# A change to a kernel

A Trainium2 kernel in raw Bass. Each change is traced through the code before it is run; then its result is given, and at the end why.

## The inputs

From the reference program:

~~~python
D_MODEL = 2048
BATCH = 1
SEQ = 512
DEPTH = 1
HEAD_DIM = 64
N_Q_HEADS = 16
N_KV_HEADS = 4
Q_PER_KV = N_Q_HEADS // N_KV_HEADS
ATTN_WIDTH = N_Q_HEADS * HEAD_DIM
KV_WIDTH = N_KV_HEADS * HEAD_DIM
WINDOW = 128
BLOCK = 128
ROPE_THETA = 500000.0
ROT_DIM = HEAD_DIM // 4
CONV_WIDTH = D_MODEL // 2
CONV_K = 3
N_MEM = 256
X_HEADS = 4
X_HEAD_DIM = 128
X_WIDTH = X_HEADS * X_HEAD_DIM
D_FF = -(-8 * D_MODEL // (3 * 256)) * 256
IN_SIZES = (ATTN_WIDTH, KV_WIDTH, KV_WIDTH, CONV_WIDTH, CONV_WIDTH, CONV_WIDTH, D_MODEL, D_MODEL)
IN_WIDTH = sum(IN_SIZES)
EPS = 1e-6
kernel_name = "hybrid_swa_sink_shortconv_gated_merge"
_drawn_inputs = setup_inputs
def setup_inputs(seed: int = 0) -> dict:
    key = jax.random.key(seed)
    ks = jax.random.split(key, 20)
    f32 = jnp.float32
    def nrm(k, shape, scale):
        return jax.random.normal(k, shape, f32) * scale
    L, D = DEPTH, D_MODEL
    return {
        "x": nrm(ks[0], (BATCH, SEQ, D), 1.0),
        "mem": nrm(ks[1], (BATCH, N_MEM, D), 1.0),
        "g_mix": 1.0 + nrm(ks[2], (L, D), 0.02),
        "w_in": nrm(ks[3], (L, D, IN_WIDTH), D ** -0.5),
        "conv_w": nrm(ks[4], (L, CONV_K, CONV_WIDTH), CONV_K ** -0.5),
        "sinks": nrm(ks[5], (L, N_Q_HEADS), 0.5),
        "w_attn_o": nrm(ks[6], (L, ATTN_WIDTH, D), ATTN_WIDTH ** -0.5),
        "w_conv_o": nrm(ks[7], (L, CONV_WIDTH, D), CONV_WIDTH ** -0.5),
        "w_out": nrm(ks[8], (L, D, D), D ** -0.5),
        "g_xattn": 1.0 + nrm(ks[9], (L, D), 0.02),
        "g_mem": 1.0 + nrm(ks[10], (L, D), 0.02),
        "w_xq": nrm(ks[11], (L, D, X_WIDTH), D ** -0.5),
        "w_xkv": nrm(ks[12], (L, D, 2 * X_WIDTH), D ** -0.5),
        "w_xo": nrm(ks[13], (L, X_WIDTH, D), X_WIDTH ** -0.5),
        "g_ffn": 1.0 + nrm(ks[14], (L, D), 0.02),
        "w_gate_up": nrm(ks[15], (L, D, 2 * D_FF), D ** -0.5),
        "w_down": nrm(ks[16], (L, D_FF, D), D_FF ** -0.5),
        "g_final": 1.0 + nrm(ks[17], (D,), 0.02),
    }
def setup_inputs(seed=0):
    import zlib
    import numpy as np
    out = dict(_drawn_inputs(seed))
    spreads = {}
    factors = {'g_mix': 2.914,
     'sinks': 64.0,
     'g_xattn': 8.0,
     'g_mem': 8.0,
     'g_ffn': 14.119,
     'g_final': 7.987}
    for name, (base, spread) in spreads.items():
        noise = np.random.default_rng([zlib.crc32(name.encode()), seed]).standard_normal(out[name].shape)
        drawn = base * np.exp(spread * noise) if base else spread * noise
        out[name] = __import__('jax').numpy.asarray(drawn.astype(out[name].dtype))
    for name, factor in factors.items():
        out[name] = (out[name] * factor).astype(out[name].dtype)
    return out
~~~

## The kernel

This version passes the check below. Parts that the changes do not touch are left out, as marked.

~~~python
from contextlib import ExitStack
import numpy as np
import concourse.bass as bass
from concourse import mybir
F32 = mybir.dt.float32
F32R = mybir.dt.float32r
ACT = mybir.ActivationFunctionType
ALU = mybir.AluOpType
P = 128
D = 2048
SEQ = 512
NMEM = 256
KT = D // P
TT = SEQ // P
MT = NMEM // P
HD = 64
NQ = 16
NKV = 4
PAIRS = NQ // 2
ROT = HD // 4
HALF = ROT // 2
THETA = 500000.0
CONV = D // 2
CT = CONV // P
TAPS = 3
XH = 4
XHD = 128
FF = -(-8 * D // (3 * 256)) * 256
FG = FF // 512
EPS = 1e-6
NEG = -3.0e38
# ... lines 32 to 38 left out
B_QKV = 0
B_CONV = B_QKV + 3 * KT
B_MERGE = B_CONV + 6 * KT
MERGE_BLOCKS = 2 * KT + 2 * CT
B_WOUT = B_MERGE + 4 * MERGE_BLOCKS
B_XQ = B_WOUT + 4 * KT
B_XK = B_XQ + KT
B_XV = B_XK + KT
B_XO = B_XV + KT
B_G0 = B_XO + 4 * XH
B_U0 = B_G0 + KT
B_FFN = B_U0 + KT
FFN_BLOCKS = 3 * KT
B_LAST = B_FFN + (FG - 1) * FFN_BLOCKS
G_QKV = 0
G_CONV = 3
G_MERGE = 9
G_WOUT = G_MERGE + 16
G_XQ = G_WOUT + 4
G_XK = G_XQ + 1
G_XV = G_XK + 1
G_XO = G_XV + 1
G_G0 = G_XO + 4
G_U0 = G_G0 + 1
G_FFN = G_U0 + 1
G_LAST = G_FFN + 6 * (FG - 1)
RAW = 4
SPL = 4
XUNITS = XH * TT
UNITS = PAIRS * TT
def x_units(k):
    first = [(3 * max(b - 1, 0) + 1) // 2 for b in (k, k + 1)]
    return range(min(first[0], XUNITS), min(first[1], XUNITS)) if k >= 1 else range(0)
def rope_table():
    inv = (THETA ** (-np.arange(0, ROT, 2, dtype=np.float32) / np.float32(ROT))).astype(np.float32)
    ang = np.arange(SEQ, dtype=np.float32)[:, None] * inv[None, :]
    return np.concatenate([np.cos(ang), np.sin(ang)], axis=1).astype(np.float32)
def build(nc, x, mem, g_mix, w_in, conv_w, sinks, w_attn_o, w_conv_o, w_out, g_xattn, g_mem,
          w_xq, w_xkv, w_xo, g_ffn, w_gate_up, w_down, g_final, rope, out):
    with ExitStack() as ctx:
        def sem(name):
            return ctx.enter_context(nc.semaphore(name))
        KB = 1024
        base = -(-nc.sbuf_base // 32) * 32
        size = 200 * KB + 7552
        ctx.enter_context(nc.sbuf_tensor("arena", [P, size + base - nc.sbuf_base], mybir.dt.uint8))
        def at(name, off, shape, dt=F32):
            return nc.alloc_sbuf_tensor_at(name, shape, dt, offset=base + off)
# ... lines 87 to 107 left out
        mem_t = at("mem_t", 128 * KB, [P, KT, 2, NMEM], F32R)
        xo_t = at("xo_t", 128 * KB, [P, XH, 2, SEQ], F32R)
        xq_t = at("xq_t", 160 * KB, [P, XH, SEQ])
        kx = at("kx", 168 * KB, [P, XH, NMEM])
        vx = at("vx", 172 * KB, [P, MT, XH * XHD])
        px = at("px", 176 * KB, [P, XUNITS, NMEM])
        act_t = at("act_t", 144 * KB, [P, 4, 2, SEQ], F32R)
# ... lines 115 to 117 left out
        tile4 = at("tile4", 192 * KB, [P, 4, SEQ])
        pt_x = at("pt_x", 96 * KB, [P, XH, MT, SEQ])
        o = 200 * KB
        rbc = at("rbc", o, [P, SEQ]); o += 2 * KB
# ... lines 122 to 143 left out
        bank = [ctx.enter_context(nc.psum_tensor(f"bank{i}", [P, 512], F32)) for i in range(8)]
        A, B = bank[0:4], bank[4:8]
        def banks(g):
            if g < G_MERGE:
                return B if g >= G_CONV or g == 1 else A
            return A if g % 2 else B
# ... lines 150 to 228 left out
            def load(n0, per, i, c, w, row, col):
                n = n0 + c
                free = 2 * (n - RAW) + 2
                if i is None:
                    if n >= RAW:
                        sp.wait_ge(s_lo, free)
                    src = w[row:row + 256, col:col + 512].rearrange("(b p) n -> p b n", p=P)
                    sp.dma_start(raw[:, n % RAW, :, :], src).then_inc(s_raw[n % RAW], 16)
                else:
                    need = sp.to_reg(i * (2 * per) + free)
                    src = w[bass.ds(row, 256), bass.ds(col, 512)].rearrange("(b p) n -> p b n", p=P)
                    sp.dma_start(raw[:, n % RAW, :, :], src).wait_op(s_lo, need, "sem-ge").then_inc(s_raw[n % RAW], 16)
# ... lines 241 to 305 left out
        def _(pe):
            def wait_block(b0, per, i, k):
                pe.wait_ge(s_lo, b0 + k + 1 + (i * per if i is not None else 0))
# ... lines 309 to 322 left out
            def rows(bk, k, n, hi, lo, tiles, inc, wait_bank=None):
                s = k % SPL
                for j in range(tiles):
                    if k == 0 and wait_bank:
                        wait_bank(j)
                    c = slice(j * P, (j + 1) * P)
                    pe.matmul(bk[j][:, :], hi[:, c], w_hi[:, s, :], start=(k == 0), stop=False)
                    pe.matmul(bk[j][:, :], hi[:, c], w_lo[:, s, :], start=False, stop=False)
                    mm = pe.matmul(bk[j][:, :], lo[:, c], w_hi[:, s, :], start=False, stop=(k == n - 1))
                    if k == n - 1:
                        mm.then_inc(s_done, inc)
                if k < n - 1:
                    mm.then_inc(s_used, 1)
            def freed(g, per=0, i=None):
                return lambda j: pe.wait_ge(s_freed, 4 * (g - 2) + j + 1 + (i * per if i is not None else 0))
            def square_sums(bk, n):
                pe.wait_ge(s_sqa, n)
                for t in range(TT):
                    mm = pe.matmul(bk[:, t:t + 1], ssq[:, t * P:(t + 1) * P], ones[:, 0:1], start=True, stop=True)
                mm.then_inc(s_sum, 1)
            def broadcast_rstd(bk, n):
                pe.wait_ge(s_rcol, n)
                for t in range(TT):
                    mm = pe.matmul(bk[:, t * P:(t + 1) * P], rcol[:, t:t + 1].to_broadcast([P, P]), ident[:, :],
                                   start=True, stop=True)
                mm.then_inc(s_rT, 1)
# ... lines 349 to 364 left out
            def qkv_transposes(g, t):
                pe.wait_ge(s_stage, 4 * g + t + 1)
                src = stage[:, t, :, :].rearrange("p h d -> p (h d)") if g < 2 else kdup[:, t, :, :, :].rearrange("p h a d -> p (h a d)")
                for q in range(4):
                    mm = pe.transpose(banks(g)[t][:, q * P:(q + 1) * P], src[:, q * P:(q + 1) * P], ident[:, :])
                mm.then_inc(s_tr, 1)
# ... lines 371 to 385 left out
            def scores(u):
                p, n = divmod(u, TT)
                c0 = 0 if n else P
                pe.wait_ge(s_qkv, 12)
                if u:
                    pe.wait_ge(s_sm, u)
                for e in range(2):
                    r = slice(HD * e, HD * e + HD)
                    mm = pe.matmul((S0, S1)[e][:, c0:256], q_t[r, p, n * P:(n + 1) * P],
                                   k_t[r, p // 2, (n - 1) * P + c0:(n + 1) * P], start=True, stop=True)
                mm.then_inc(s_s, 1)
            def probs_transposes(u):
                n = u % TT
                pe.wait_ge(s_p, u + 1)
                if u:
                    pe.wait_ge(s_pts, u)
                else:
                    pe.wait_ge(s_qkv, 12)
                for c in range(0 if n else 1, 2):
                    for e in range(2):
                        mm = pe.transpose(PT[:, (2 * c + e) * P:(2 * c + e + 1) * P],
                                          probs[:, u % 3, e, c * P:(c + 1) * P], ident[:, :])
                mm.then_inc(s_pT, 1)
            def heads(u):
                p, n = divmod(u, TT)
                pe.wait_ge(s_pts, u + 1)
                if u:
                    pe.wait_ge(s_olo, u)
                for c in range(0 if n else 1, 2):
                    mm = pe.matmul(O[:, 0:256], v_d[:, n - 1 + c, p // 2, :, :].rearrange("p a d -> p (a d)"),
                                   pt_s[:, c, :, :].rearrange("p e q -> p (e q)"), start=(c == 0 or n == 0), stop=(c == 1))
                mm.then_inc(s_o, 1)
            for g in range(6):
                for k in range(KT):
                    wait_block(B_CONV + KT * g, 0, None, k)
                    if g == 0 and k == 0:
                        pe.wait_ge(s_qkv, 8)
                    def wb(j):
                        if g:
                            pe.wait_ge(s_freed, 4 * (G_CONV + g - 1) + j + 1)
                    columns(B, k, KT, h_hi[:, k, :], h_lo[:, k, :], wait_bank=wb)
                    if g == 0 and 6 <= k < 10:
                        qkv_transposes(2, k - 6)
                    slot = KT // 2 * g + k // 2
                    if k % 2 == 0:
                        if 0 <= slot - 11 < UNITS:
                            heads(slot - 11)
                    else:
                        if 0 <= slot - 7 < UNITS:
                            scores(slot - 7)
                        if 0 <= slot - 9 < UNITS:
                            probs_transposes(slot - 9)
            pe.wait_ge(s_olo, UNITS)
            with pe.Fori(0, 4) as i:
                b, g = B_MERGE, G_MERGE
                for kind in range(4):
                    n = KT if kind % 2 == 0 else CT
                    for k in range(n):
                        wait_block(b, MERGE_BLOCKS, i, k)
                        if kind % 2 == 0:
                            hi, lo = h_hi[:, k, :], h_lo[:, k, :]
                        else:
                            if kind == 1:
                                pe.wait_ge(s_clo, k + 1)
                            src = conv_t if kind == 1 else attn_t
                            hi, lo = src[:, k, 0, :], src[:, k, 1, :]
                        columns(banks(g), k, n, hi, lo, wait_bank=freed(g, 16, i))
                    b += n
                    g += 1
            with pe.Fori(0, 2) as i:
                for c in range(2):
                    for k in range(KT):
                        wait_block(B_WOUT + KT * c, 2 * KT, i, k)
                        pe.wait_ge(s_mlo, k + 1)
                        columns(banks(G_WOUT + c), k, KT, mrg_t[:, k, 0, :], mrg_t[:, k, 1, :],
                                wait_bank=freed(G_WOUT + c, 8, i))
            for k in range(KT):
                wait_block(B_XQ, 0, None, k)
                pe.wait_ge(s_hlo, k + 1)
                columns(banks(G_XQ), k, KT, h_hi[:, k, :], h_lo[:, k, :], wait_bank=freed(G_XQ))
                if k == 9:
                    square_sums(B[0], KT)
                if k == 12:
                    broadcast_rstd(B[0], 2)
                if 10 <= k < 14:
                    for m in range(2 * (k - 10), 2 * (k - 10) + 2):
                        kg, t = divmod(m, MT)
                        if m == 0:
                            pe.wait_ge(s_mn, MT)
                        if m >= 3:
                            pe.wait_ge(s_mtlo, m - 2)
                        for q in range(4):
                            mm = pe.transpose(B[1 + m % 3][:, q * P:(q + 1) * P],
                                              mem_n[:, t, (4 * kg + q) * P:(4 * kg + q + 1) * P], ident[:, :])
                        mm.then_inc(s_mT, 1)
            for k in range(KT):
                wait_block(B_XK, 0, None, k)
                if k == 0:
                    pe.wait_ge(s_mtlo, 8)
                    pe.wait_ge(s_rbc, 2)
                columns(banks(G_XK), k, KT, mem_t[:, k, 0, :], mem_t[:, k, 1, :], width=NMEM)
            def x_scores(u):
                h, t = divmod(u, TT)
                if u == 0:
                    pe.wait_ge(s_freed, 4 * G_XK + 4)
                if u >= 4:
                    pe.wait_ge(s_xe, u - 3)
                pe.matmul(B[u % 4][:, 0:NMEM], xq_t[:, h, t * P:(t + 1) * P], kx[:, h, :],
                          start=True, stop=True).then_inc(s_xs, 1)
            def x_transposes(h):
                for c in range(MT):
                    if h:
                        pe.wait_ge(s_xpt, 2 * (h - 1) + c + 1)
                    else:
                        pe.wait_ge(s_freed, 4 * G_XQ + 3 + c)
                    for t in range(TT):
                        pe.wait_ge(s_xp, TT * h + t + 1)
                        mm = pe.transpose(A[2 + c][:, t * P:(t + 1) * P], px[:, TT * h + t, c * P:(c + 1) * P], ident[:, :])
                    mm.then_inc(s_xpT, 1)
            for k in range(KT):
                wait_block(B_XV, 0, None, k)
                rows(banks(G_XV), k, KT, mem_t[:, k, 0, :], mem_t[:, k, 1, :], MT, 2, wait_bank=freed(G_XV))
                for u in x_units(k):
                    x_scores(u)
                for u in x_units(k - 3):
                    if u % TT == TT - 1:
                        x_transposes(u // TT)
            for h in range(XH):
                if h == 0:
                    pe.wait_ge(s_freed, 4 * G_XV + 4)
                pe.wait_ge(s_xpt, 2 * h + 2)
                for c in range(MT):
                    mm = pe.matmul(B[h][:, :], vx[:, c, h * XHD:(h + 1) * XHD], pt_x[:, h, c, :],
                                   start=(c == 0), stop=(c == MT - 1))
                mm.then_inc(s_xoo, 1)
            for c in range(4):
                for k in range(XH):
                    wait_block(B_XO + XH * c, 0, None, k)
                    pe.wait_ge(s_xolo, k + 1)
                    def wb(j):
                        if c == 0:
                            pe.wait_ge(s_xolo, j + 1)
                        if c >= 2:
                            pe.wait_ge(s_freed, 4 * (G_XO + c - 2) + j + 1)
                    columns(banks(G_XO + c), k, XH, xo_t[:, k, 0, :], xo_t[:, k, 1, :], wait_bank=wb)
            def hidden(g, b, per_g, per_b, i, norm=False):
                for k in range(KT):
                    wait_block(b, per_b, i, k)
                    if norm:
                        pe.wait_ge(s_hlo, KT + k + 1)
                    columns(banks(g), k, KT, h_hi[:, k, :], h_lo[:, k, :], wait_bank=freed(g, per_g, i))
                    if norm and k == 12:
                        square_sums(A[0], 2 * KT)
                    if norm and k == 14:
                        broadcast_rstd(A[0], 3)
            def down(g, b, alo, per_g, per_b, i):
                for c in range(4):
                    for k in range(4):
                        wait_block(b + 4 * c, per_b, i, k)
                        if c == 0:
                            pe.wait_ge(s_alo, alo + k + 1 + (i * 4 if i is not None else 0))
                        columns(banks(g + c), k, 4, act_t[:, k, 0, :], act_t[:, k, 1, :], wait_bank=freed(g + c, per_g, i))
            hidden(G_G0, B_G0, 0, 0, None, norm=True)
            pe.wait_ge(s_rbc, 3)
            hidden(G_U0, B_U0, 0, 0, None)
            with pe.Fori(0, FG - 1) as i:
                hidden(G_FFN, B_FFN, 24, FFN_BLOCKS, i)
                down(G_FFN + 1, B_FFN + KT, 0, 24, FFN_BLOCKS, i)
                hidden(G_FFN + 5, B_FFN + 2 * KT, 24, FFN_BLOCKS, i)
            down(G_LAST, B_LAST, 4 * (FG - 1), 0, 0, None)
            FB = banks(G_LAST)
            square_sums(FB[0], 3 * KT)
            for m in range(TT * 4):
                t, kg = divmod(m, 4)
                bk = bank[(m + 1) % 8] if FB is A else bank[(m + 5) % 8]
                if m >= 7:
                    pe.wait_ge(s_y, m - 7 if m > 7 else 1)
                if m == 7:
                    pe.wait_ge(s_rcol, 4)
                if m >= 8:
                    pe.wait_ge(s_y, m - 7)
                for q in range(4):
                    mm = pe.transpose(bk[:, q * P:(q + 1) * P], acc[:, 4 * kg + q, t * P:(t + 1) * P], ident[:, :])
                mm.then_inc(s_fT, 1)
        @block.scalar
        def _(act):
            def hi(b0, g, k, gain=None, per=0, gper=0, i=None):
                n = (b0 + k) // 2
                s = (b0 + k) % SPL
                if k % 2 == 0:
                    act.wait_ge(s_raw[n % RAW], 16 * (n // RAW + 1) + (i * (2 * per) if i is not None else 0))
                if k == SPL - 1 and g:
                    act.wait_ge(s_done, 4 * g + (i * (4 * gper) if i is not None else 0))
                elif b0 + k >= SPL:
                    before = g if k >= SPL else g - 1
                    act.wait_ge(s_used, b0 + k - SPL + 1 - before + (i * (per - gper) if i is not None else 0))
                sc = 1.0 if gain is None else gain[:, k:k + 1]
                nc.scalar.activation(w_hi[:, s, :], raw[:, n % RAW, (b0 + k) % 2, :], ACT.Copy, scale=sc).then_inc(s_hi, 1)
            def group(b0, g, n, gain=None, per=0, gper=0, i=None, after=None):
                for k in range(n):
                    hi(b0, g, k, gain, per, gper, i)
                    if after and n > 4 and 4 <= k < 8:
                        after(k - 4)
                if after and n <= 4:
                    for j in range(4):
                        after(j)
            for m in range(TT * 4):
                t, kg = divmod(m, 4)
                act.wait_ge(s_xT, m + 1)
                nc.scalar.activation(h_hi[:, 4 * kg:4 * kg + 4, t * P:(t + 1) * P],
                                     bank[m % 8][:, :].rearrange("p (k q) -> p k q", k=4), ACT.Copy).then_inc(s_xhi, 1)
                if m == 4:
                    act.wait_ge(s_parT, 1)
                    nc.scalar.activation(par[:, :], bank[7][:, 0:88], ACT.Copy).then_inc(s_par, 1)
                    act.wait_ge(s_par, 1)
            def root(n, dst, var):
                act.wait_ge(s_var, n)
                nc.scalar.activation(dst, var, ACT.Sqrt).then_inc(s_root, 1)
            def q_out(g, t):
                act.wait_ge(s_tr, 4 * g + t + 1)
                dst = q_t[:, 4 * g:4 * g + 4, t * P:(t + 1) * P] if g < 2 else k_t[:, :, t * P:(t + 1) * P]
                nc.scalar.activation(dst, banks(g)[t][:, :].rearrange("p (k q) -> p k q", k=4), ACT.Copy).then_inc(s_qkv, 1)
            for g in range(3):
                for k in range(KT):
                    hi(B_QKV + KT * g, G_QKV + g, k, gmix)
                    if g == 0 and 4 <= k < 8:
                        if k > 4:
                            act.wait_ge(s_ssx, k - 4)
                        nc.scalar.activation(x_sq[:, :], x_nat[:, k - 4, :], ACT.Square,
                                             accum_out=ssx[:, k - 4:k - 3]).then_inc(s_ssx, 1)
# ... lines 616 to 619 left out
            def exps(u):
                r, n = u % 3, u % TT
                s, c0 = st_a[:, u % 4], 0 if n else P
                act.wait_ge(s_sm, u + 1)
                for e in range(2):
                    nc.scalar.activation(probs[:, r, e, c0:256], probs[:, r, e, c0:256], ACT.Exp, bias=s[:, 1, e:e + 1],
                                         accum_out=s[:, 2, e:e + 1])
                nc.scalar.activation(s[:, 3, :], s[:, 4, :], ACT.Exp).then_inc(s_e, 1)
            def probs_out(u):
                act.wait_ge(s_pT, u + 1)
                if u:
                    act.wait_ge(s_o, u)
                c0 = 0 if u % TT else 1
                nc.scalar.activation(pt_s[:, c0:2, :, :].rearrange("p c e q -> p (c e q)"),
                                     PT_[:, 256 * c0:512], ACT.Copy).then_inc(s_pts, 1)
            def heads_hi(u):
                p, n = divmod(u, TT)
                act.wait_ge(s_o, u + 1)
                for e in range(2):
                    r = slice(HD * e, HD * e + HD)
                    last = nc.scalar.activation(attn_t[r, p, 0, n * P:(n + 1) * P], O_[r, e * P:(e + 1) * P], ACT.Copy)
                last.then_inc(s_ohi, 1)
            PT_, O_ = A[2], A[3]
            for g in range(6):
                for k in range(KT):
                    hi(B_CONV + KT * g, G_CONV + g, k, gmix)
                    if g == 0 and 10 <= k < 14:
                        q_out(2, k - 10)
                    if g == 3 and 8 <= k < 12:
                        act.wait_ge(s_freed, 4 * (G_CONV + 2) + k - 7)
                        nc.scalar.activation(conv_t[:, k - 8, 0, :], tile4[:, k - 8, :], ACT.Copy).then_inc(s_chi, 1)
                    if k % 2:
                        slot = KT // 2 * g + k // 2
                        if 0 <= slot - 12 < UNITS:
                            heads_hi(slot - 12)
                        if 0 <= slot - 11 < UNITS:
                            probs_out(slot - 11)
                        if 0 <= slot - 8 < UNITS:
                            exps(slot - 8)
            def conv_hi(j):
                act.wait_ge(s_freed, 4 * (G_CONV + 5) + j + 1)
                nc.scalar.activation(conv_t[:, 4 + j, 0, :], tile4[:, j, :], ACT.Copy).then_inc(s_chi, 1)
            def gate(g, func, gper=0, i=None):
                def f(j):
                    act.wait_ge(s_freed, 4 * g + j + 1 + (i * (4 * gper) if i is not None else 0))
                    nc.scalar.activation(tile4[:, j, :], tile4[:, j, :], func).then_inc(s_gate, 1)
                return f
            def merged_hi(k):
                if k == 0:
                    act.wait_ge(s_done, 4 * (G_MERGE + 13) + 4)
                if k == 8:
                    act.wait_ge(s_done, 4 * (G_MERGE + 15) + 4)
                if k >= 8:
                    act.wait_ge(s_mg, k + 1)
                nc.scalar.activation(mrg_t[:, k, 0, :], acc[:, k, :], ACT.Copy).then_inc(s_mhi, 1)
            M, G, MB = B_MERGE, G_MERGE, MERGE_BLOCKS
            group(M, G, KT, gmix, after=conv_hi)
            with act.Fori(0, 3) as i:
                group(M + KT, G + 1, CT, None, MB, 4, i, gate(G, ACT.Sigmoid, 4, i))
                group(M + KT + CT, G + 2, KT, gmix, MB, 4, i)
                group(M + 2 * KT + CT, G + 3, CT, None, MB, 4, i, gate(G + 2, ACT.Sigmoid, 4, i))
                group(M + MB, G + 4, KT, gmix, MB, 4, i)
            M += 3 * MB
            G += 12
            group(M + KT, G + 1, CT, after=gate(G, ACT.Sigmoid))
            act.wait_ge(s_mg, 8)
            for k in range(KT):
                hi(M + KT + CT, G + 2, k, gmix)
                if k >= 8:
                    merged_hi(k - 8)
            group(M + 2 * KT + CT, G + 3, CT, after=gate(G + 2, ACT.Sigmoid))
            def h_part(t, src):
                act.wait_ge(s_hs, t + 1)
                nc.scalar.activation(h_hi[:, t % KT, :], src, ACT.Copy).then_inc(s_hhi, 1)
            def square(t, src, dst):
                if t % KT >= 4:
                    act.wait_ge(s_sqa, t - 3)
                nc.scalar.activation(dst, src, ACT.Square).then_inc(s_sqr, 1)
            def wout_after(t):
                j = t % 4
                h_part(t, tile4[:, j, :])
                square(t, tile4[:, j, :], acc[:, 12 + j, :])
            for k in range(KT):
                hi(B_WOUT, G_WOUT, k)
                if k >= 6 and k < 14:
                    merged_hi(k + 2)
            for c in range(1, 4):
                for k in range(KT):
                    hi(B_WOUT + KT * c, G_WOUT + c, k)
                    if k in (4, 6, 8, 10):
                        wout_after(4 * (c - 1) + k // 2 - 2)
                    if c == 3 and k in (5, 11):
                        t = k // 11
                        if t:
                            act.wait_ge(s_ssm, t)
                        else:
                            act.wait_ge(s_mem, 16)
                        nc.scalar.activation(mem_sq[:, :], mem_n[:, t, :], ACT.Square, accum_out=ssm[:, t:t + 1]).then_inc(s_ssm, 1)
                    if c == 3 and k == 13:
                        root(2, rmem[:, :], rtm2[:, :])
            def mem_hi(m):
                kg, t = divmod(m, MT)
                act.wait_ge(s_mT, m + 1)
                nc.scalar.activation(mem_t[:, 4 * kg:4 * kg + 4, 0, t * P:(t + 1) * P],
                                     B[1 + m % 3][:, :].rearrange("p (k q) -> p k q", k=4), ACT.Copy).then_inc(s_mthi, 1)
            def rbc_out(bk, n):
                act.wait_ge(s_rT, n)
                nc.scalar.activation(rbc[:, :], bk[:, :], ACT.Copy).then_inc(s_rbc, 1)
            for k in range(KT):
                hi(B_XQ, G_XQ, k, gx)
                if k in (4, 6, 8, 10):
                    wout_after(12 + k // 2 - 2)
                if k == 13:
                    root(3, rcol[:, :], rtm[:, :])
                if k >= 13:
                    mem_hi(2 * (k - 13))
                    mem_hi(2 * (k - 13) + 1)
                if k == 15:
                    rbc_out(B[0], 2)
            for k in range(KT):
                hi(B_XK, G_XK, k, gm)
                if k == 0:
                    mem_hi(6)
                    mem_hi(7)
            def x_exp(u):
                act.wait_ge(s_xm, u + 1)
                nc.scalar.activation(px[:, u, :], B[u % 4][:, 0:NMEM], ACT.Exp, bias=st_x[:, 1, u:u + 1],
                                     scale=XHD ** -0.5, accum_out=st_x[:, 2, u:u + 1]).then_inc(s_xe, 1)
            def probs_after(k):
                for u in x_units(k - 7):
                    if u % TT == TT - 1:
                        h = u // TT
                        for c in range(MT):
                            act.wait_ge(s_xpT, 2 * h + c + 1)
                            nc.scalar.activation(pt_x[:, h, c, :], A[2 + c][:, :], ACT.Copy).then_inc(s_xpt, 1)
            for k in range(KT):
                hi(B_XV, G_XV, k, gm)
                for u in x_units(k - 3):
                    x_exp(u)
                probs_after(k)
            for k in range(XH - 1):
                hi(B_XO, G_XO, k)
                probs_after(KT + k)
            act.wait_ge(s_done, 4 * G_XV + 4)
            nc.scalar.activation(vx[:, 1, :], banks(G_XV)[1][:, :], ACT.Copy).then_inc(s_freed, 2)
            hi(B_XO, G_XO, XH - 1)
            for h in range(XH):
                act.wait_ge(s_xoo, h + 1)
                nc.scalar.activation(xo_t[:, h, 0, :], B[h][:, :], ACT.Copy).then_inc(s_xohi, 1)
            for n in range(4, 16):
                hi(B_XO + n // 4 * 4, G_XO + n // 4, n % 4)
                if n >= 7:
                    h_part(KT + n - 7, acc[:, n - 7, :])
            for k in range(KT):
                hi(B_G0, G_G0, k, gf)
                if k < 7:
                    h_part(KT + 9 + k, acc[:, 9 + k, :])
                if 6 <= k < 14:
                    for t in (2 * (k - 6), 2 * (k - 6) + 1):
                        square(KT + t, acc[:, t, :], tile4[:, t % 4, :])
            def hidden_hi(n0, i=None):
                def f(j):
                    act.wait_ge(s_upp, n0 + j + 1 + (i * 4 if i is not None else 0))
                    nc.scalar.activation(act_t[:, j, 0, :], tile4[:, j, :], ACT.Copy).then_inc(s_ahi, 1)
                return f
            for k in range(KT):
                hi(B_U0, G_U0, k, gf)
                if k == 0:
                    root(4, rcol[:, :], rtm[:, :])
                if k == 2:
                    rbc_out(A[0], 3)
                if 4 <= k < 8:
                    gate(G_G0, ACT.Silu)(k - 4)
            with act.Fori(0, FG - 1) as i:
                b, g, per = B_FFN, G_FFN, FFN_BLOCKS
                group(b, g, KT, gf, per, 6, i, hidden_hi(0, i))
                group(b + KT, g + 1, 4, None, per, 6, i, gate(g, ACT.Silu, 6, i))
                for c in range(1, 4):
                    group(b + KT + 4 * c, g + 1 + c, 4, None, per, 6, i)
                group(b + 2 * KT, g + 5, KT, gf, per, 6, i)
            for k in range(4):
                if k == 3:
                    hidden_hi(4 * (FG - 1))(0)
                hi(B_LAST, G_LAST, k)
            for j in range(1, 4):
                hidden_hi(4 * (FG - 1))(j)
            def f_sq(c):
                def f(j):
                    act.wait_ge(s_freed, 4 * (G_LAST + c) + j + 1)
                    square(2 * KT + 4 * c + j, acc[:, 4 * c + j, :], tile4[:, j, :])
                return f
            for c in range(1, 4):
                group(B_LAST + 4 * c, G_LAST + c, 4, after=f_sq(c - 1))
            for j in range(4):
                f_sq(3)(j)
            root(5, rcol[:, :], rtm[:, :])
        @block.vector
        def _(dve):
            step = [0]
            def link(ins):
                ins.then_inc(s_v, 1)
                step[0] += 1
                dve.wait_ge(s_v, step[0])
            def rsqrt(n, dst, var, tmp, total):
                nc.vector.tensor_scalar(var, total, 1.0 / D, EPS, ALU.mult, ALU.add).then_inc(s_var, 1)
                dve.wait_ge(s_root, n)
                link(nc.vector.reciprocal(dst, dst))
                link(nc.vector.tensor_tensor(tmp, dst, dst, ALU.mult))
                link(nc.vector.tensor_tensor(tmp, tmp, var, ALU.mult))
                link(nc.vector.tensor_scalar(tmp, tmp, -0.5, 1.5, ALU.mult, ALU.add))
                return nc.vector.tensor_tensor(dst, dst, tmp, ALU.mult)
            def lo(b0, per, i, k, g=None):
                n = (b0 + k) // 2
                s = (b0 + k) % SPL
                dve.wait_ge(s_hi, b0 + k + 1 + (i * per if i is not None else 0))
                src = raw[:, n % RAW, (b0 + k) % 2, :]
                if g is None:
                    nc.vector.tensor_tensor(w_lo[:, s, :], src, w_hi[:, s, :], ALU.subtract).then_inc(s_lo, 1)
                else:
                    nc.vector.scalar_tensor_tensor(w_lo[:, s, :], src, g[:, k:k + 1], w_hi[:, s, :],
                                                   ALU.mult, ALU.subtract).then_inc(s_lo, 1)
            def group(b0, n, g=None, per=0, i=None, after=None):
                for k in range(n):
                    lo(b0, per, i, k, g)
                    if after and n > 4 and 3 <= k < 7:
                        after(k - 3)
                if after and n <= 4:
                    for j in range(4):
                        after(j)
            def out_of(g, j, per=0, i=None):
                dve.wait_ge(s_freed, 4 * g + j + 1 + (i * per if i is not None else 0))
            def done(g, j, per=0, i=None):
                dve.wait_ge(s_done, 4 * g + j + 1 + (i * per if i is not None else 0))
            for m in range(TT * 4):
                t, kg = divmod(m, 4)
                dve.wait_ge(s_xhi, m + 1)
                sl = (slice(None), slice(4 * kg, 4 * kg + 4), slice(t * P, (t + 1) * P))
                nc.vector.tensor_tensor(h_lo[sl], bank[m % 8][:, :].rearrange("p (k q) -> p k q", k=4), h_hi[sl],
                                        ALU.subtract).then_inc(s_xlo, 1)
            def rotate(v, nh, t):
                t1, t2 = v[:, :, 0:HALF], v[:, :, HALF:ROT]
                cos = cs[:, t, 0, :].unsqueeze(1).to_broadcast([P, nh, HALF])
                sin = cs[:, t, 1, :].unsqueeze(1).to_broadcast([P, nh, HALF])
                r = rtmp
                nc.vector.tensor_tensor(r[:, 0, 0:nh, :], t1, cos, ALU.mult)
                nc.vector.tensor_tensor(r[:, 1, 0:nh, :], t2, sin, ALU.mult)
                nc.vector.tensor_tensor(r[:, 2, 0:nh, :], t2, cos, ALU.mult)
                link(nc.vector.tensor_tensor(r[:, 3, 0:nh, :], t1, sin, ALU.mult))
                nc.vector.tensor_tensor(t1, r[:, 0, 0:nh, :], r[:, 1, 0:nh, :], ALU.subtract)
                return nc.vector.tensor_tensor(t2, r[:, 2, 0:nh, :], r[:, 3, 0:nh, :], ALU.add)
            def qkv_out(g, t):
                done(g, t)
# ... lines 872 to 910 left out
            def normalised(u):
                s, c0 = st_a[:, u % 4], 0 if u % TT else P
                dve.wait_ge(s_e, u + 1)
                link(nc.vector.tensor_tensor(s[:, 5, :], s[:, 2, :], s[:, 3, :], ALU.add))
                link(nc.vector.reciprocal(s[:, 5, :], s[:, 5, :]))
                for e in range(2):
                    ins = nc.vector.tensor_scalar(probs[:, u % 3, e, c0:256], probs[:, u % 3, e, c0:256], s[:, 5, e:e + 1], None, ALU.mult)
                ins.then_inc(s_p, 1)
            def heads_lo(u):
                p, n = divmod(u, TT)
                dve.wait_ge(s_ohi, u + 1)
                for e in range(2):
                    r = slice(HD * e, HD * e + HD)
                    q = slice(n * P, (n + 1) * P)
                    ins = nc.vector.tensor_tensor(attn_t[r, p, 1, q], A[3][r, e * P:(e + 1) * P], attn_t[r, p, 0, q], ALU.subtract)
                ins.then_inc(s_olo, 1)
            def c_out(g, j):
                done(G_CONV + g, j)
                nc.vector.tensor_tensor(tile4[:, j, :], B[j][:, :], rbc[:, :], ALU.mult).then_inc(s_freed, 1)
            def c_more(g, j):
                dve.wait_ge(s_freed, 4 * (G_CONV + g) + j + 1)
                link(nc.vector.tensor_tensor(tile4[:, j, :], tile4[:, j, :], rbc[:, :], ALU.mult))
            def v_out(g, j):
                done(G_CONV + g, j)
                nc.vector.tensor_tensor(vpad[:, j, 2:2 + SEQ], B[j][:, :], tile4[:, j, :], ALU.mult).then_inc(s_freed, 1)
            def v_more(g, j):
                ct = 4 * (g // 3) + j
                tap = [par[:, 4 * KT + CT * a + ct:4 * KT + CT * a + ct + 1] for a in range(TAPS)]
                dve.wait_ge(s_freed, 4 * (G_CONV + g) + j + 1)
                link(nc.vector.tensor_scalar(tile4[:, j, :], vpad[:, j, 0:SEQ], tap[0], None, ALU.mult))
                link(nc.vector.scalar_tensor_tensor(tile4[:, j, :], vpad[:, j, 1:1 + SEQ], tap[1], tile4[:, j, :], ALU.mult, ALU.add))
                link(nc.vector.scalar_tensor_tensor(tile4[:, j, :], vpad[:, j, 2:2 + SEQ], tap[2], tile4[:, j, :], ALU.mult, ALU.add))
                link(nc.vector.tensor_tensor(tile4[:, j, :], tile4[:, j, :], rbc[:, :], ALU.mult))
            def y_out_(g, j):
                done(G_CONV + g, j)
                nc.vector.tensor_tensor(tile4[:, j, :], B[j][:, :], tile4[:, j, :], ALU.mult).then_inc(s_freed, 1)
            def y_more(g, j):
                ct = 4 * (g // 3) + j
                dve.wait_ge(s_chi, ct + 1)
                nc.vector.tensor_tensor(conv_t[:, ct, 1, :], tile4[:, j, :], conv_t[:, ct, 0, :], ALU.subtract).then_inc(s_clo, 1)
            outs, more = (c_out, v_out, y_out_), (c_more, v_more, y_more)
            def conv_out(g):
                for j in range(4):
                    outs[g % 3](g, j)
# ... lines 955 to 975 left out
            def gate_out(g, per=0, i=None):
                def f(j):
                    done(g, j, per, i)
                    if g == G_G0:
                        dve.wait_ge(s_rbc, 3)
                    nc.vector.tensor_tensor(tile4[:, j, :], banks(g)[j][:, :], rbc[:, :], ALU.mult).then_inc(s_freed, 1)
                return f
            def branch_out(g, first, gates, t, per=0, gper=0, i=None):
                def f(j):
                    done(g, j, per, i)
                    dve.wait_ge(s_gate, gates + j + 1 + (i * gper if i is not None else 0))
                    dst = acc[:, t + j, :] if i is None else acc[:, bass.ds(i * 4 + t + j, 1), :].rearrange("p a n -> p (a n)")
                    nc.vector.tensor_tensor(dst if first else tile4[:, j, :], banks(g)[j][:, :], tile4[:, j, :],
                                            ALU.mult).then_inc(s_freed, 1)
                    if not first:
                        out_of(g, j, per, i)
                        nc.vector.tensor_tensor(dst, dst, tile4[:, j, :], ALU.add).then_inc(s_mg, 1)
                return f
            M, G = B_MERGE, G_MERGE
# ... lines 995 to 1002 left out
                group(b, CT, None, per, i, gate_out(G, 16, i))
                group(b + CT, KT, gmix, per, i, branch_out(G + 1, True, 0, 0, 16, 8, i))
                group(b + CT + KT, CT, None, per, i, gate_out(G + 2, 16, i))
                group(b + 2 * CT + KT, KT, gmix, per, i, branch_out(G + 3, False, 4, 0, 16, 8, i))
            M += 3 * MERGE_BLOCKS
            G += 12
            def merged_lo(k):
                dve.wait_ge(s_mhi, k + 1)
                nc.vector.tensor_tensor(mrg_t[:, k, 1, :], acc[:, k, :], mrg_t[:, k, 0, :], ALU.subtract).then_inc(s_mlo, 1)
            group(M + KT, CT, None, after=gate_out(G))
            for k in range(KT):
                lo(M + KT + CT, 0, None, k, gmix)
                if 3 <= k < 7:
                    branch_out(G + 1, True, 24, 12)(k - 3)
                if k >= 10:
                    merged_lo(k - 10)
            for k in range(6, 8):
                merged_lo(k)
            group(M + 2 * KT + CT, CT, None, after=gate_out(G + 2))
            def h_sum(g, t, dst):
                j = t % 4
                done(g, j)
                nc.vector.tensor_tensor(dst, banks(g)[j][:, :], h_hi[:, t % KT, :], ALU.add).then_inc(s_freed, 1)
                dve.wait_ge(s_freed, 4 * g + j + 1)
                nc.vector.tensor_tensor(dst, dst, h_lo[:, t % KT, :], ALU.add).then_inc(s_hs, 1)
            def h_part(t, src):
                dve.wait_ge(s_hhi, t + 1)
                nc.vector.tensor_tensor(h_lo[:, t % KT, :], src, h_hi[:, t % KT, :], ALU.subtract).then_inc(s_hlo, 1)
            def add_square(t, sq):
                dve.wait_ge(s_sqr, t + 1)
                if t % KT == 0:
                    nc.vector.tensor_copy(ssq[:, :], sq).then_inc(s_sqa, 1)
                else:
                    dve.wait_ge(s_sqa, t)
                    nc.vector.tensor_tensor(ssq[:, :], ssq[:, :], sq, ALU.add).then_inc(s_sqa, 1)
            def wout_after(c, k):
                if k in (5, 7, 9, 11):
                    t = 4 * c + (k - 5) // 2
                    h_part(t, tile4[:, t % 4, :])
                    add_square(t, acc[:, 12 + t % 4, :])
                if k in (3, 5, 7, 9):
                    t = 4 * c + (k - 3) // 2
                    h_sum(G_WOUT + c, t, tile4[:, t % 4, :])
            for k in range(KT):
                lo(B_WOUT, 0, None, k)
                if 3 <= k < 7:
                    branch_out(G + 3, False, 28, 12)(k - 3)
                if k >= 8:
                    merged_lo(k)
            for c in range(1, 4):
                for k in range(KT):
                    lo(B_WOUT + KT * c, 0, None, k)
                    wout_after(c - 1, k)
                    if c == 3 and k == 12:
                        dve.wait_ge(s_ssm, MT)
                        link(rsqrt(2, rmem[:, :], rtm2[:, :], rtp[:, 0:MT], ssm[:, :]))
                    if c == 3 and k >= 14:
                        t = k - 14
                        nc.vector.tensor_scalar(mem_n[:, t, :], mem_n[:, t, :], rmem[:, t:t + 1], None, ALU.mult).then_inc(s_mn, 1)
            def rstd(n, bk):
                dve.wait_ge(s_sum, n)
                rsqrt(n + 2, rcol[:, :], rtm[:, :], rtp[:, :], bk[:, 0:TT]).then_inc(s_rcol, 1)
                dve.wait_ge(s_rcol, n + 1)
            def mem_lo(m):
                kg, t = divmod(m, MT)
                dve.wait_ge(s_mthi, m + 1)
                ks, ts = slice(4 * kg, 4 * kg + 4), slice(t * P, (t + 1) * P)
                nc.vector.tensor_tensor(mem_t[:, ks, 1, ts], B[1 + m % 3][:, :].rearrange("p (k q) -> p k q", k=4),
                                        mem_t[:, ks, 0, ts], ALU.subtract).then_inc(s_mtlo, 1)
            for k in range(KT):
                lo(B_XQ, 0, None, k, gx)
                wout_after(3, k)
                if k == 12:
                    rstd(1, B[0])
                if k >= 13:
                    mem_lo(2 * (k - 13))
                    mem_lo(2 * (k - 13) + 1)
            def xq_out(j):
                done(G_XQ, j)
                if j == 0:
                    dve.wait_ge(s_rbc, 2)
                nc.vector.tensor_tensor(xq_t[:, j, :], banks(G_XQ)[j][:, :], rbc[:, :], ALU.mult).then_inc(s_freed, 1)
            def kx_out(j):
                done(G_XK, j)
                nc.vector.tensor_copy(kx[:, j, :], banks(G_XK)[j][:, 0:NMEM]).then_inc(s_freed, 1)
            def x_max(u):
                dve.wait_ge(s_xs, u + 1)
                link(nc.vector.tensor_reduce(st_x[:, 0, u:u + 1], B[u % 4][:, 0:NMEM], mybir.AxisListType.X, ALU.max))
                nc.vector.tensor_scalar(st_x[:, 1, u:u + 1], st_x[:, 0, u:u + 1], -(XHD ** -0.5), None, ALU.mult).then_inc(s_xm, 1)
            def x_norm(u):
                dve.wait_ge(s_xe, u + 1)
                link(nc.vector.reciprocal(st_x[:, 3, u:u + 1], st_x[:, 2, u:u + 1]))
                nc.vector.tensor_scalar(px[:, u, :], px[:, u, :], st_x[:, 3, u:u + 1], None, ALU.mult).then_inc(s_xp, 1)
            for k in range(KT):
                lo(B_XK, 0, None, k, gm)
                if k == 0:
                    mem_lo(6)
                    mem_lo(7)
                if 3 <= k < 7:
                    xq_out(k - 3)
            for k in range(KT):
                lo(B_XV, 0, None, k, gm)
                if k == 2:
                    for j in range(4):
                        kx_out(j)
                for u in x_units(k - 4):
                    x_norm(u)
                for u in x_units(k - 3):
                    x_max(u)
            for k in range(XH - 1):
                lo(B_XO, 0, None, k)
            done(G_XV, 1)
            nc.vector.tensor_copy(vx[:, 0, :], banks(G_XV)[0][:, :]).then_inc(s_freed, 2)
            lo(B_XO, 0, None, XH - 1)
            for h in range(XH):
                dve.wait_ge(s_xohi, h + 1)
                nc.vector.tensor_tensor(xo_t[:, h, 1, :], B[h][:, :], xo_t[:, h, 0, :], ALU.subtract).then_inc(s_xolo, 1)
            def xo_after(n):
                t = n - 6
                if 0 <= t < KT:
                    h_sum(G_XO + t // 4, KT + t, acc[:, t, :])
                if 1 <= t < KT + 1:
                    h_part(KT + t - 1, acc[:, t - 1, :])
            for n in range(4, 16):
                lo(B_XO + n // 4 * 4, 0, None, n % 4)
                xo_after(n)
            for k in range(KT):
                lo(B_G0, 0, None, k, gf)
                xo_after(16 + k)
                if 7 <= k < 15:
                    for t in (2 * (k - 7), 2 * (k - 7) + 1):
                        add_square(KT + t, tile4[:, t % 4, :])
            rstd(2, A[0])
            def hidden_out(g, gates, n0, per=0, i=None):
                def f(j):
                    done(g, j, per, i)
                    dve.wait_ge(s_gate, gates + j + 1 + (i * 4 if i is not None else 0))
                    nc.vector.tensor_tensor(up[:, j, :], banks(g)[j][:, :], rbc[:, :], ALU.mult).then_inc(s_freed, 1)
                    out_of(g, j, per, i)
                    nc.vector.tensor_tensor(tile4[:, j, :], up[:, j, :], tile4[:, j, :], ALU.mult).then_inc(s_upp, 1)
                    dve.wait_ge(s_ahi, n0 + j + 1 + (i * 4 if i is not None else 0))
                    nc.vector.tensor_tensor(act_t[:, j, 1, :], tile4[:, j, :], act_t[:, j, 0, :], ALU.subtract).then_inc(s_alo, 1)
                return f
            def down_out(g, c, per=0, i=None):
                def f(j):
                    done(g, j, per, i)
                    t = 4 * c + j
                    nc.vector.tensor_tensor(acc[:, t, :], acc[:, t, :], banks(g)[j][:, :], ALU.add).then_inc(s_freed, 1)
                return f
            group(B_U0, KT, gf, after=gate_out(G_G0))
            with dve.Fori(0, FG - 1) as i:
                b, per = B_FFN, FFN_BLOCKS
                group(b, KT, gf, per, i, hidden_out(G_FFN - 1, 32, 0, 24, i))
                group(b + KT, 4, None, per, i, gate_out(G_FFN, 24, i))
                for c in range(1, 4):
                    group(b + KT + 4 * c, 4, None, per, i, down_out(G_FFN + c, c - 1, 24, i))
                group(b + 2 * KT, KT, gf, per, i, down_out(G_FFN + 4, 3, 24, i))
            for k in range(4):
                if k == 3:
                    hidden_out(G_LAST - 1, 32 + 4 * (FG - 1), 4 * (FG - 1))(0)
                lo(B_LAST, 0, None, k)
            for j in range(1, 4):
                hidden_out(G_LAST - 1, 32 + 4 * (FG - 1), 4 * (FG - 1))(j)
            def last_out(g, c):
                def f(j):
                    t = 4 * c + j
                    done(g, j)
                    nc.vector.tensor_tensor(acc[:, t, :], acc[:, t, :], banks(g)[j][:, :], ALU.add).then_inc(s_freed, 1)
                    add_square(2 * KT + t, tile4[:, j, :])
                return f
            for c in range(1, 4):
                group(B_LAST + 4 * c, 4, after=last_out(G_LAST + c - 1, c - 1))
            for j in range(4):
                last_out(G_LAST + 3, 3)(j)
            FB = banks(G_LAST)
            rstd(3, FB[0])
            dve.wait_ge(s_gfin, 16)
            for m in range(TT * 4):
                t, kg = divmod(m, 4)
                bk = bank[(m + 1) % 8] if FB is A else bank[(m + 5) % 8]
                dve.wait_ge(s_fT, m + 1)
                f = slice(512 * kg, 512 * kg + 512)
                nc.vector.scalar_tensor_tensor(y_out[:, t, f], bk[:, :], rcol[:, t:t + 1], gfin[:, f],
                                               ALU.mult, ALU.mult).then_inc(s_y, 1)
_INS = ["x", "mem", "g_mix", "w_in", "conv_w", "sinks", "w_attn_o", "w_conv_o", "w_out", "g_xattn", "g_mem",
        "w_xq", "w_xkv", "w_xo", "g_ffn", "w_gate_up", "w_down", "g_final"]
def kernel(**inputs):
    import concourse.bacc as bacc
    from concourse.bass_utils import run_bass_kernel_spmd
    nc = bacc.Bacc("TRN2", target_bir_lowering=False, num_devices=1)
    arrays, args = {}, []
    for name in _INS:
        a = np.ascontiguousarray(inputs[name])
        arrays[f"in_{name}_dram"] = a
        args.append(nc.dram_tensor(f"in_{name}_dram", a.shape, mybir.dt.from_np(a.dtype), kind="ExternalInput").ap())
    arrays["rope_dram"] = rope_table()
    args.append(nc.dram_tensor("rope_dram", (SEQ, 2 * HALF), F32, kind="ExternalInput").ap())
    args.append(nc.dram_tensor("out_0_dram", (1, SEQ, D), F32, kind="ExternalOutput").ap())
    build(nc, *args)
    r = run_bass_kernel_spmd(nc, [arrays], core_ids=[0])
    return r.results[0]["out_0_dram"]
~~~

## The check

Each version is built for the chip and then run in the instruction-level simulator with its race detector on. The run must end, and the outputs must be finite and agree with the reference within bounds. A version can fail by a data race, a semaphore race, a deadlock, NaN or inf, wrong values, a read of memory that it has not written, or a refusal by the build. The simulator fills memory that was never written with NaN and refuses most reads of bytes that still belong to an earlier tile.

## Change 1, to the kernel above

~~~diff
--- before.py
+++ after.py
@@ -507,7 +507,7 @@
                 rows(banks(G_XV), k, KT, mem_t[:, k, 0, :], mem_t[:, k, 1, :], MT, 2, wait_bank=freed(G_XV))
                 for u in x_units(k):
                     x_scores(u)
-                for u in x_units(k - 3):
+                for u in x_units(k - 4):
                     if u % TT == TT - 1:
                         x_transposes(u // TT)
             for h in range(XH):
@@ -746,7 +746,7 @@
                 nc.scalar.activation(px[:, u, :], B[u % 4][:, 0:NMEM], ACT.Exp, bias=st_x[:, 1, u:u + 1],
                                      scale=XHD ** -0.5, accum_out=st_x[:, 2, u:u + 1]).then_inc(s_xe, 1)
             def probs_after(k):
-                for u in x_units(k - 7):
+                for u in x_units(k - 8):
                     if u % TT == TT - 1:
                         h = u // TT
                         for c in range(MT):
@@ -754,7 +754,7 @@
                             nc.scalar.activation(pt_x[:, h, c, :], A[2 + c][:, :], ACT.Copy).then_inc(s_xpt, 1)
             for k in range(KT):
                 hi(B_XV, G_XV, k, gm)
-                for u in x_units(k - 3):
+                for u in x_units(k - 4):
                     x_exp(u)
                 probs_after(k)
             for k in range(XH - 1):
@@ -763,6 +763,7 @@
             act.wait_ge(s_done, 4 * G_XV + 4)
             nc.scalar.activation(vx[:, 1, :], banks(G_XV)[1][:, :], ACT.Copy).then_inc(s_freed, 2)
             hi(B_XO, G_XO, XH - 1)
+            probs_after(KT + XH - 1)
             for h in range(XH):
                 act.wait_ge(s_xoo, h + 1)
                 nc.scalar.activation(xo_t[:, h, 0, :], B[h][:, :], ACT.Copy).then_inc(s_xohi, 1)
@@ -1105,10 +1106,10 @@
                 if k == 2:
                     for j in range(4):
                         kx_out(j)
-                for u in x_units(k - 4):
-                    x_norm(u)
                 for u in x_units(k - 3):
                     x_max(u)
+                for u in x_units(k - 5):
+                    x_norm(u)
             for k in range(XH - 1):
                 lo(B_XO, 0, None, k)
             done(G_XV, 1)
~~~

### Trace

1. The diff, hunk by hunk.
 - PE: `x_transposes` moves from `x_units(k - 3)` to `x_units(k - 4)`; touches A[2], A[3], px, s_xp, s_xpt, s_xpT.
 - ACT `probs_after`: `k - 7` becomes `k - 8`; touches pt_x, A[2..3], s_xpT, s_xpt.
 - ACT `x_exp`: `k - 3` becomes `k - 4`; touches px, B[u % 4], st_x, s_xm, s_xe.
 - ACT: new call `probs_after(KT + XH - 1)` after `hi(B_XO, G_XO, XH - 1)`.
 - DVE: `x_max` stays at `k - 3` but now comes first; `x_norm` moves from `k - 4` to `k - 5`; touches px, st_x, s_xe, s_xp.

2. The unit table, with XUNITS = 16 and bound (3·max(b-1,0)+1)//2. Bounds for b = 1..12 are 0, 2, 3, 5, 6, 8, 9, 11, 12, 14, 15, 17 (cut to 16). So x_units(1) = {0,1}, (2) = {2}, (3) = {3,4}, (4) = {5}, (5) = {6,7}, (6) = {8}, (7) = {9,10}, (8) = {11}, (9) = {12,13}, (10) = {14}, (11) = {15}; from 12 on it is empty. Head-closing units 3, 7, 11, 15 sit at 3, 5, 8, 11.

3. PE hunk. Heads 0..3 are transposed at k = 7, 9, 12, 15. The last trip is k = 15 = KT - 1, so all four calls still occur inside `for k in range(KT)`.

4. ACT `probs_after`. Heads land at 11, 13, 16, 19. The XV loop reaches 15, the XO loop calls 16, 17, 18, and the added line calls 19. Is head 3's pt_x evacuation lost? No: `probs_after(KT + XH - 1)` covers 19, before the `s_xoo` waits.

5. ACT `x_exp`. Unit 15 is at k = 15, the final trip; all 16 exps are issued. Bank reuse: `x_scores(u)` waits `s_xe` at `u - 3`, the exp of unit u-4, which itself follows `s_xm`. B[u % 4] therefore has been read by both engines before the overwrite, whatever the delay.

6. Does the extra delay make a cycle at an early trip? PE at k = 5 issues score 7 and waits s_xe >= 4, exp 3, at ACT k = 7. ACT's `hi` for k = 7 needs block 3 used, which PE passed before k = 5. exp 3 needs max 3, at DVE k = 6, whose `lo` needs hi(6). No cycle there.

7. A middle trip. PE k = 9, head 1, waits s_xp >= 8 (norm 7, DVE k = 10) and s_xpt >= 1, 2 (ACT k = 11). hi(11) needs block 7 used, done. ACT k = 11 exps 9 and 10, whose maxes come at DVE k = 10, scored at PE k = 7. Then s_xpT >= 2 was met at PE k = 7. Progress continues. PE k = 12, head 2, needs norm 11 (DVE k = 13) and ACT's probs_after(13), with hi(13) needing block 9; both reachable.

8. DVE order within a trip: `x_max` for k-3 precedes `x_norm` for k-5. At k = 8 it waits s_xs >= 8, scores from PE k = 5, then s_xe >= 5, exps 3 and 4 from ACT k = 7. Neither wait depends on DVE k = 8's own later work, so the swap blocks nothing.

9. DVE last trips for `x_norm`. k = 14 gives x_units(9) = {12,13}; k = 15 gives x_units(10) = {14}. Unit 15 would need k = 16, and the loop is `for k in range(KT)`, ending at 15. Is it picked up in the following XO loop? That loop holds only `lo(B_XO, 0, None, k)`, followed by `done(G_XV, 1)`, the vx copy, `lo` and the `s_xohi` waits. No tail call exists, unlike the ACT side. Under the old offset, k = 15 gave x_units(11) = {15}, so this loss is new.

10. Who waits on it? `.then_inc(s_xp, 1)` in `x_norm` is the only printed increment, so s_xp ends at 15. PE at k = 15 runs x_transposes(3), and for c = 0, t = 3 executes `pe.wait_ge(s_xp, TT * h + t + 1)` = 16. That wait never passes. s_xpT stays at 6; ACT stalls in the added probs_after(19) on s_xpT >= 7; DVE stalls at s_xohi >= 1. Every later phase depends on PE. The left-out DVE lines are earlier and show no sign of the unit.

11. Weighing: memory ordering in the changed accesses is covered by their waits, those on s_xs, s_xm, s_xe, s_xp, s_xpT and s_xpt among them, so no earlier race or wrong value appears. Un-normalised px for unit 15 is never consumed, because PE stops first. The missing 16th increment is certain on every schedule; the forecast is a hang with PE waiting on s_xp for 16.

Verdict before the run: it deadlocks (chance of passing: 2 in 100).

### Result

The version deadlocked.

~~~text
DeadlockException: Deadlock detected!
simulate(): machine quiescent with 25 timeline(s) still parked — deadlock:
  core 0 I-11691: parked on SemWait { wait: SyncWait { sync_type: semaphore, id: 164, ant_name: Some("xheads_hi_ready"), wait_mode: sem_ge_imm, wait_value: Some(1), wait_reg: None }, receive_overhead_ns: 7 }
  core 0 I-5378: parked on SemWait { wait: SyncWait { sync_type: semaphore, id: 160, ant_name: Some("xprobs_ready"), wait_mode: sem_ge_imm, wait_value: Some(16), wait_reg: None }, receive_overhead_ns: 29 }
[cut]
~~~

## Trying a fix

Step 9 found the fault: `x_norm(15)` has no trip left. I-5378, parked on `xprobs_ready` for 16, is step 10's PE wait; I-11691, on `xheads_hi_ready` for 1, is its DVE wait. The cut hides the rest. A DVE tail must supply norm 15 before `s_xohi`.

~~~diff
--- before.py
+++ after.py
@@ -1113,4 +1113,6 @@
             for k in range(XH - 1):
                 lo(B_XO, 0, None, k)
+                for u in x_units(KT + k - 5):
+                    x_norm(u)
             done(G_XV, 1)
             nc.vector.tensor_copy(vx[:, 0, :], banks(G_XV)[0][:, :]).then_inc(s_freed, 2)
~~~

The tail calls `x_units(11)` = {15}, then two empty ranges, so `s_xp` reaches 16. Norm 15 needs exp 15, issued on ACT at k = 15, and `hi(B_XO, G_XO, 0)`, whose slot the PE released before its stall. ACT then evacuates head 2 at KT, and PE can transpose head 3. The risk is a second cycle at this phase boundary or an alias in left-out lines; the printed waits show neither. Chance of passing: 94 in 100.

The patched version passed the check.

The run confirms that the sixteenth increment of `s_xp` arrives and that no second fault shows; the patched version was not run on a chip. The patch cures the fault: `x_norm(15)` is now issued and its px normalised. It keeps every delay of the change. The last normalisation now queues behind `lo(B_XO, 0, None, 0)`; by the printed waits a call directly before the XO loop, with index `KT - 5`, should serve as well.

## Why change 1 failed

The deciding rule comes from the code: a wait for a count passes only if the increments issued add up to at least that count. Before the change, x_units(k - 4) at k = 15 gave {15}, so the loop itself issued the last normalisation. A chip would hang too (not run): the Trainium skill's page on debugging hangs names an unsatisfiable set of semaphore waits as a cause.

The trace in hindsight. The forecast was right. Steps 9 and 10 decided it, by running the last trip and naming the waits left behind, and both hold. Recounted: the unit table, transposes at k = 7, 9, 12 and 15, evacuations at 11, 13, 16 and 19, and s_xpT stopping at 6 all agree with the code. Step 10 judged the left-out lines to hold no increment of s_xp, which was an inference; the parked wait for 16 settles it. The orderings in steps 5 to 8 are consistent with the patched version passing with those same lines.

To carry over. When a software-pipelined stage is delayed by one or more trips, evaluate its index at the loop's last trip on every engine, and check that code after the loop, or added trips, issues the units that fall beyond it and their semaphore increments.
